# A change to a kernel

A Trainium2 kernel in Tile. Each change is traced through the code before it is run; then its result is given, and at the end why.

## The inputs

From the reference program:

~~~python
D_MODEL = 1024
BATCH = 1
SEQ = 256
DEPTH = 2
GRID_W = 64
HEAD_DIM = 64
BLOCK = 128
A_HEADS = 8
A_KV = 2
B_HEADS = 8
B_KV = 2
WINDOW = 128
C_HEADS = 16
NA_ROWS = 8
NA_COLS = 16
MEM_LEN = 256
M_HEADS = 4
M_HEAD_DIM = 128
MEM_W = M_HEADS * M_HEAD_DIM
REL_BUCKETS = 32
REL_MAX_DIST = 128
ROPE_THETA = 10000.0
EPS = 1e-6
MIX_EVEN = A_HEADS * HEAD_DIM + B_HEADS * HEAD_DIM + MEM_W
MIX_ODD = C_HEADS * HEAD_DIM + MEM_W
SPLIT_EVEN = [A_HEADS * HEAD_DIM, A_KV * HEAD_DIM, A_KV * HEAD_DIM,
              B_HEADS * HEAD_DIM, B_KV * HEAD_DIM, B_KV * HEAD_DIM,
              MEM_W, MIX_EVEN]
SPLIT_ODD = [C_HEADS * HEAD_DIM, C_HEADS * HEAD_DIM, C_HEADS * HEAD_DIM,
             MEM_W, MIX_ODD]
IN_EVEN = sum(SPLIT_EVEN)
IN_ODD = sum(SPLIT_ODD)
N_EVEN = (DEPTH + 1) // 2
N_ODD = DEPTH // 2
DEPTH_2 = 1
ATT_WIDTH = D_MODEL // 2
N_ATT_HEADS = ATT_WIDTH // HEAD_DIM
CONV_WIDTH = D_MODEL - ATT_WIDTH
CONV_K = 3
N_MEM_HEADS = 4
D_FF = 4 * D_MODEL
def setup_inputs(seed=0):
    out = dict(first_inputs(seed))
    for name, value in second_inputs(seed + 1).items():
        if name != "x":
            out[name + "_2"] = value
    return out
def setup_inputs(seed=0):
    import zlib
    import numpy as np
    out = dict(_drawn_inputs(seed))
    spreads = {}
    factors = {'norm_gain': 3.595,
     'mem_norm_gain': 8.0,
     'q_norm_a': 8.0,
     'k_norm_a': 8.0,
     'sink_b': 8.0,
     'g_mix_2': 3.605,
     'g_attn_out_2': 8.0,
     'g_conv_out_2': 8.0,
     'g_xattn_2': 8.0,
     'g_mem_2': 8.0,
     'g_mlp_2': 5.023,
     'g_final_2': 2.737}
    for name, (base, spread) in spreads.items():
        noise = np.random.default_rng([zlib.crc32(name.encode()), seed]).standard_normal(out[name].shape)
        drawn = base * np.exp(spread * noise) if base else spread * noise
        out[name] = __import__('jax').numpy.asarray(drawn.astype(out[name].dtype))
    for name, factor in factors.items():
        out[name] = (out[name] * factor).astype(out[name].dtype)
    return out
~~~

## The kernel

This version passes the check below. Parts that the changes do not touch are left out, as marked.

~~~python
import math
from collections import deque
from contextlib import ExitStack
import numpy as np
import concourse.bass as bass
import concourse.tile as tile
from concourse import mybir
F32 = mybir.dt.float32
F32R = mybir.dt.float32r
AF = mybir.ActivationFunctionType
ALU = mybir.AluOpType
AX = mybir.AxisListType
P = 128
S = 256
D = 1024
KT = D // P
EPS = 1e-6
NEG = -1e30
GAIN_ROWS = {"norm0": 0, "norm1": 8, "memn": 16, "mix": 24, "attn": 32, "conv": 36,
             "xattn": 40, "mem2": 48, "mlp": 56, "convw": 64}
N_GAIN_ROWS = 76
C_ID, C_COS, C_SIN, C_DIL, C_COL, C_END = 0, 128, 256, 384, 640, 704
class Kernel:
    def __init__(self, ctx, tc, a, out):
        self.tc, self.nc, self.a, self.out = tc, tc.nc, a, out
        pool = lambda name, bufs, **k: ctx.enter_context(tc.tile_pool(name=name, bufs=bufs, **k))
        self.base = pool("base", 1)
        self.wp = pool("wp", 4)
        self.wk = pool("wk", 2)
        self.bp = pool("bp", SLOTS)
        self.ps = pool("ps", 2, space=bass.MemoryType.PSUM)
        self.dr = pool("dr", 1, space=bass.MemoryType.DRAM)
        self.n = 0
        self.bg = deque()
        self.credit = 0.0
        self.rate = 0.0
    def name(self, s):
        self.n += 1
        return f"{s}_{self.n}"
    def psum(self, tag, shape=None):
        bufs = {"mm": 4, "sc": 2, "at": 2}[tag]
        return self.ps.tile(shape or [P, 2, S], F32, tag=tag, name=self.name(tag), bufs=bufs)
    def slot(self, shape, name, dtype=F32R):
        return self.bp.tile(shape, dtype, tag="b4", name=self.name(name), bufs=SLOTS)
    def work(self, tag, shape, bufs, dtype=F32):
        return self.wk.tile(shape, dtype, tag=tag, name=self.name(tag), bufs=bufs)
    def later(self, tag, step):
        self.bg.append((tag, step))
    def pace(self):
        self.credit = min(self.credit + self.rate, 2.0)
        while self.credit >= 1.0 and self.bg:
            self.credit -= 1.0
            self.step()
    def flush(self, tag):
        while any(t == tag for t, _ in self.bg):
            self.step()
    def step(self):
        f = self.bg.popleft()[1]
        if f:
            f()
    def consts(self):
        nc, a = self.nc, self.a
        self.x = self.base.tile([P, 2, D], F32, name="x")
        self.c = self.base.tile([P, C_END], F32, name="cst")
        for c in range(2):
            cs = slice(c * 512, (c + 1) * 512)
            nc.sync.dma_start(self.x[:, :, cs], a["x"][0, :, cs].rearrange("(t p) d -> p t d", p=P))
        rows = self.work("p", [N_GAIN_ROWS, P], PB)
        nc.scalar.dma_start(self.c[:, :P], a["const"][:, :P])
        nc.scalar.dma_start(rows, a["gains"])
        nc.scalar.dma_start(self.c[:, P:], a["const"][:, P:])
        self.mhalf = self.base.tile([P, 8], F32, name="mhalf")
        nc.gpsimd.memset(self.mhalf, -0.5)
        self.ones = self.base.tile([P, 1], F32, name="ones")
        nc.gpsimd.memset(self.ones, 1.0)
        self.ident = self.c[:, C_ID:C_ID + P]
        gp = self.psum("at")
        nc.tensor.transpose(gp[:, 0, :N_GAIN_ROWS], rows, self.ident[:N_GAIN_ROWS, :N_GAIN_ROWS])
        self.g = self.base.tile([P, N_GAIN_ROWS], F32, name="gT")
        nc.vector.tensor_copy(self.g, gp[:, 0, :N_GAIN_ROWS])
    def gcol(self, key, k):
        r = GAIN_ROWS[key] + k
        return self.g[:, r:r + 1]
    def rope_tables(self):
        nc, a = self.nc, self.a
        gq = self.base.tile([P, 2, 64], F32, name="gq")
        for i, key in enumerate(("q_norm_a", "k_norm_a")):
            nc.scalar.dma_start(gq[:, i, :], a[key].to_broadcast([P, 64]))
        cos = self.c[:, C_COS:C_COS + 128].rearrange("p (t f) -> p t f", t=2)
        sin = self.c[:, C_SIN:C_SIN + 128].rearrange("p (t f) -> p t f", t=2)
        tab = self.base.tile([P, 2, 2, 2, 64], F32, name="ropetab")
        for i in range(2):
            for t in range(2):
                nc.gpsimd.tensor_tensor(tab[:, i, 0, t, :], cos[:, t, :], gq[:, i, :], ALU.mult)
                gv = gq[:, i, :].rearrange("p (h b c) -> p h b c", h=2, b=2)
                sv = sin[:, t, :].rearrange("p (h b c) -> p h b c", h=2, b=2)
# ... lines 97 to 100 left out
    def window_bias(self):
        nc, a = self.nc, self.a
        self.sink = self.base.tile([P, 2, 8], F32, name="sink")
        nc.scalar.dma_start(self.sink[:, 0, :], a["sink_b"].to_broadcast([P, 8]))
        nc.gpsimd.tensor_scalar(self.sink[:, 1, :], self.sink[:, 0, :], -1.0, None, ALU.mult)
        rb = self.base.tile([33, 8], F32, name="rb")
# ... lines 107 to 112 left out
        nc.tensor.matmul(uf[:8, :], rb, oh, start=True, stop=True)
        us = self.work("tanh", [8, 512], 2)
        nc.scalar.activation(us, uf[:8, :], AF.Copy, scale=-1.0)
        self.wb = self.dr.tile([8, 512], F32, name="wb")
        nc.scalar.dma_start(self.wb, us)
    def load(self, w, r0, nk, c0, n):
        raw = self.wp.tile([P, nk, n], F32, tag="raw", name=self.name("raw"), bufs=3)
        self.nc.sync.dma_start(raw, w[r0:r0 + nk * P, c0:c0 + n].rearrange("(k p) c -> p k c", p=P))
        return raw
    def split(self, src):
        shape = list(src.shape)
        h = self.wp.tile(shape, F32R, tag="wh", name=self.name("wh"), bufs=4)
        l = self.wp.tile(shape, F32R, tag="wl", name=self.name("wl"), bufs=4)
        with self.tc.high_priority(offset=BOOST):
            self.nc.scalar.activation(h, src, AF.Copy)
            self.nc.vector.tensor_tensor(l, src, h.bitcast(F32), ALU.subtract)
        return h, l
    def mm3(self, out, sh, sl, mh, ml, start, stop):
        nc = self.nc
        nc.tensor.matmul(out, sh, mh, start=start, stop=False)
        nc.tensor.matmul(out, sh, ml, start=False, stop=False)
        nc.tensor.matmul(out, sl, mh, start=False, stop=stop)
    def proj_t(self, w, c0, hT, n=256, tag="mm"):
        raw = self.load(w, 0, KT, c0, n)
        po = self.psum(tag)
        for f in range(n // P):
            wh, wl = self.split(raw[:, :, f * P:(f + 1) * P])
            for k in range(KT):
                self.mm3(po[:, f, :], wh[:, k, :], wl[:, k, :], hT(0, k), hT(1, k), k == 0, k == KT - 1)
                if k % 4 == 3:
                    self.pace()
        return po[:, :n // P, :]
    def proj_n(self, pieces, nk, n, hT, banks=None, start=True, stop=True):
        nc = self.nc
        po = banks or [self.psum("mm", [P, 512]) for _ in range(2)]
        for k0, view in pieces:
            wh, wl = self.split(view)
            for t in range(2):
                ts = slice(t * P, (t + 1) * P)
                for j in range(view.shape[1]):
                    k = k0 + j
                    o = po[t][:, :n]
                    xh, xl = hT(0, k)[:, ts], hT(1, k)[:, ts]
                    nc.tensor.matmul(o, xh, wh[:, j, :], start=start and k == 0, stop=False)
                    nc.tensor.matmul(o, xh, wl[:, j, :], start=False, stop=False)
                    nc.tensor.matmul(o, xl, wh[:, j, :], start=False, stop=stop and k == nk - 1)
                self.pace()
        return po
    def wide(self, w, r0, nk, c0, n=512):
        per = 1024 // n
        for k0 in range(0, nk, 4):
            raw = self.load(w, r0 + k0 * P, 4, c0, n)
            for j in range(0, 4, per):
                yield k0 + j, raw[:, j:j + per, :]
    def square_sums(self, src, c, ms):
        for t in range(2):
            junk = self.work("p", [P, 512], PB)
            v = src[:, t, c * 512:(c + 1) * 512]
            if t:
                self.nc.vector.tensor_tensor_reduce(out=junk, in0=v, in1=v, scale=1.0 / D, scalar=0.0, op0=ALU.mult,
                                                    op1=ALU.add, accum_out=ms[:, c, t:t + 1])
            else:
                self.nc.scalar.activation(junk, v, AF.Square, scale=1.0 / 32.0, accum_out=ms[:, c, t:t + 1])
    def rstd(self, ms):
        nc = self.nc
        r = self.work("rstd", [P, 2], 4)
        nc.vector.scalar_tensor_tensor(r, ms[:, 0, :], EPS, ms[:, 1, :], ALU.add, ALU.add)
        nc.gpsimd.tensor_tensor(r, r, self.mhalf[:, :2], ALU.pow)
        return r
    def norm_t(self, src, key, ms=None, scaled=True):
        nc = self.nc
        if scaled:
            if ms is None:
                ms = self.work("ms", [P, 2, 2], 4)
                for c in range(2):
                    self.square_sums(src, c, ms)
            r = self.rstd(ms)
        tiles = [[None, None], [None, None]]
        for c in range(2):
            xn = src[:, :, c * 512:(c + 1) * 512]
            if scaled:
                xn = self.slot([P, 2, 512], "xn", F32)
                for t in range(2):
                    nc.vector.tensor_scalar(xn[:, t, :], src[:, t, c * 512:(c + 1) * 512], r[:, t:t + 1], None,
                                            ALU.mult)
            for l in range(2):
                tiles[l][c] = self.slot([P, 4, S], "hT")
            for k2 in range(2):
                pt = self.psum("at" if k2 else "sc")
                for j in range(2):
                    k = 2 * k2 + j
                    for t in range(2):
                        nc.tensor.transpose(pt[:, j, t * P:(t + 1) * P], xn[:, t, k * P:(k + 1) * P], self.ident)
                for j in range(2):
                    k = 2 * k2 + j
                    g = self.gcol(key, 4 * c + k)
                    h, l = tiles[0][c][:, k, :], tiles[1][c][:, k, :]
                    nc.scalar.activation(h, pt[:, j, :], AF.Copy, scale=g)
                    nc.vector.scalar_tensor_tensor(l, pt[:, j, :], g, h.bitcast(F32), ALU.mult, ALU.subtract)
        return lambda l, k: tiles[l][k // 4][:, k % 4, :]
    def norm_nat(self, gain, ms, after=None):
        nc = self.nc
        gb = self.slot([P, D], "gb", F32)
        nc.gpsimd.dma_start(gb, gain.rearrange("(o d) -> o d", o=1).to_broadcast([P, D]))
        r = self.rstd(ms)
        for c in range(2):
            cs = slice(c * 512, (c + 1) * 512)
            for t in range(2):
                nc.vector.scalar_tensor_tensor(self.x[:, t, cs], self.x[:, t, cs], r[:, t:t + 1], gb[:, cs],
                                               ALU.mult, ALU.mult)
            if after:
                after(c)
    def mem_norm(self, tag, src, key):
        nc = self.nc
        halves = [self.slot([P, 2, 512], "memraw", F32) for _ in range(2)]
        ms = self.work("ms", [P, 2, 2], 4)
        for c in range(2):
            nc.scalar.dma_start(halves[c], src[0, :, c * 512:(c + 1) * 512].rearrange("(t p) c -> p t c", p=P))
        def squares(c):
            for t in range(2):
                junk = self.work("p", [P, 512], PB)
                nc.scalar.activation(junk, halves[c][:, t, :], AF.Square, scale=1.0 / 32.0,
                                     accum_out=ms[:, c, t:t + 1])
        def scale():
            r = self.rstd(ms)
            for c in range(2):
                for t in range(2):
                    nc.vector.tensor_scalar(halves[c][:, t, :], halves[c][:, t, :], r[:, t:t + 1], None, ALU.mult)
        for step in (lambda: squares(0), lambda: squares(1), scale, None, None):
            self.later(tag, step)
        return self.turns(tag, halves, key)
    def norm_later(self, tag, key, ms, idle):
        nc = self.nc
        halves = [None, None]
        def scale():
            r = self.rstd(ms)
            for c in range(2):
                halves[c] = self.slot([P, 2, 512], "xn", F32)
                for t in range(2):
                    nc.vector.tensor_scalar(halves[c][:, t, :], self.x[:, t, c * 512:(c + 1) * 512], r[:, t:t + 1],
                                            None, ALU.mult)
        for step in [scale] + [None] * idle:
            self.later(tag, step)
        return self.turns(tag, halves, key)
    def turns(self, tag, halves, key):
        nc = self.nc
        tiles = [[None, None], [None, None]]
        def turn(c, k2):
            if k2 == 0:
                for l in range(2):
                    tiles[l][c] = self.slot([P, 4, S], "mT")
            pt = self.psum("at")
            for j in range(2):
                k = 2 * k2 + j
                for t in range(2):
                    nc.tensor.transpose(pt[:, j, t * P:(t + 1) * P], halves[c][:, t, k * P:(k + 1) * P], self.ident)
            for j in range(2):
                k = 2 * k2 + j
                g = self.gcol(key, 4 * c + k)
                h, l = tiles[0][c][:, k, :], tiles[1][c][:, k, :]
                nc.scalar.activation(h, pt[:, j, :], AF.Copy, scale=g)
                nc.vector.scalar_tensor_tensor(l, pt[:, j, :], g, h.bitcast(F32), ALU.mult, ALU.subtract)
        for c in range(2):
            for k2 in range(2):
                self.later(tag, lambda c=c, k2=k2: turn(c, k2))
        return lambda l, k: tiles[l][k // 4][:, k % 4, :]
    def hilo(self, h, l, po, scale=1.0):
        nc = self.nc
        nc.scalar.activation(h, po, AF.Copy, scale=scale)
        if scale == 1.0:
            nc.vector.tensor_tensor(l, po, h.bitcast(F32), ALU.subtract)
        else:
            nc.vector.scalar_tensor_tensor(l, po, scale, h.bitcast(F32), ALU.mult, ALU.subtract)
    def q_stack(self, po, scale):
        nc = self.nc
        q = self.slot([P, 4, S], "qs")
        qv = q.rearrange("p (r e) s -> p r e s", e=2)
        lo, up = slice(0, 64), slice(64, 128)
        for e, own, other in ((0, lo, up), (1, up, lo)):
            nc.scalar.activation(qv[own, :, e, :], po[own], AF.Copy, scale=scale)
            nc.vector.scalar_tensor_tensor(qv[other, :, e, :], po[own], scale, qv[own, :, e, :].bitcast(F32),
                                           ALU.mult, ALU.subtract)
        return q
    def k_stack(self, po, pairs=2):
        nc = self.nc
        if pairs == 2:
            ks = [self.slot([P, 4, S], "ks") for _ in range(2)]
        else:
            k = self.slot([P, 2, 2, S], "ks")
            ks = [k[:, 0], k[:, 1]]
        kv = [t.rearrange("p (r e) s -> p r e s", e=2) for t in ks]
        lo, up = slice(0, 64), slice(64, 128)
        for e, own, other in ((0, lo, up), (1, up, lo)):
            nc.scalar.activation(kv[0][own, :, e, :], po[own], AF.Copy)
            nc.vector.tensor_tensor(kv[1][own, :, e, :], po[own], kv[0][own, :, e, :].bitcast(F32), ALU.subtract)
            for l in range(2):
                nc.gpsimd.dma_start(kv[l][other, :, e, :], kv[l][own, :, e, :])
        return ks
    def v_pairs(self, po):
        nc = self.nc
        tiles = [[self.slot([P, 4, 192], "vp") for _ in range(2)] for _ in range(2)]
        for k in range(2):
            for l in range(2):
                nc.gpsimd.memset(tiles[l][k][:, :, 64:128].bitcast(F32), 0.0)
            src = po[k].rearrange("p (r e c) -> p r e c", e=2, c=64)
            h, l = (tiles[l][k].rearrange("p r (b c) -> p r b c", c=64)[:, :, 0::2, :] for l in range(2))
            nc.scalar.activation(h, src, AF.Copy)
            nc.vector.tensor_tensor(l, src, h.bitcast(F32), ALU.subtract)
        return tiles
    def scores_stacked(self, q, kh, kl, spans):
        nc = self.nc
        sc = self.psum("sc")
        for t, (k0, n) in enumerate(spans):
            o = sc[:, t, :n]
            nc.tensor.matmul(o, q[:, t * P:(t + 1) * P], kh[:, k0:k0 + n], start=True, stop=False)
            nc.tensor.matmul(o, q[:, t * P:(t + 1) * P], kl[:, k0:k0 + n], start=False, stop=True)
        return sc
    def scores_full(self, parts):
        sc = self.psum("sc")
        for t in range(2):
            ts = slice(t * P, (t + 1) * P)
            for i, (qh, ql, kh, kl) in enumerate(parts):
                self.mm3(sc[:, t, :], qh[:, ts], ql[:, ts], kh, kl, i == 0, i == len(parts) - 1)
        return sc
    def softmax(self, sc, bias=None, sink=None, causal=False):
        nc = self.nc
        n = [P, S] if causal else [S, S]
        p = self.work("p", [P, 2, S], PB)
        st = self.work("st", [P, 8], 8)
        nmax, ssum, rinv = st[:, 0:2], st[:, 2:4], st[:, 4:6]
        if bias is None:
            nc.vector.tensor_reduce(nmax, sc, AX.X, ALU.max, negate=True)
            src, sign = sc, 1.0
        else:
            for t in range(2):
                nc.vector.tensor_tensor_reduce(out=p[:, t, :n[t]], in0=sc[:, t, :n[t]], in1=bias[t], scale=1.0,
                                               scalar=-NEG, op0=ALU.add, op1=ALU.min, accum_out=nmax[:, t:t + 1])
            if sink is not None:
                nc.vector.tensor_scalar(nmax, nmax, sink[1], None, ALU.min)
            src, sign = p, -1.0
        for t in range(2):
            nc.scalar.activation(p[:, t, :n[t]], src[:, t, :n[t]], AF.Exp, bias=nmax[:, t:t + 1], scale=sign,
                                 accum_out=ssum[:, t:t + 1])
        if sink is not None:
            es = st[:, 6:8]
            nc.scalar.activation(es, nmax, AF.Exp, bias=sink[0])
            nc.vector.tensor_tensor(ssum, ssum, es, ALU.add)
        nc.vector.reciprocal(rinv, ssum)
        return p, rinv
    def weights(self, p, rinv, causal=False):
        nc = self.nc
        n = [P, S] if causal else [S, S]
        pt = self.psum("at")
        ph = self.work("ph", [P, 2, S], PH, F32R)
        pl = self.work("pl", [P, 2, S], PH, F32R)
        for t in range(2):
            nc.vector.tensor_scalar(p[:, t, :n[t]], p[:, t, :n[t]], rinv[:, t:t + 1], None, ALU.mult)
            for k in range(n[t] // P):
                nc.tensor.transpose(pt[:, k, t * P:(t + 1) * P], p[:, t, k * P:(k + 1) * P], self.ident)
        if causal:
            for k in range(2):
                self.hilo(ph[:, k, k * P:], pl[:, k, k * P:], pt[:, k, k * P:])
        else:
            self.hilo(ph, pl, pt)
        return ph, pl
    def pv_pair(self, w0, w1, v0, v1, causal=False):
        nc = self.nc
        po = self.psum("at")
        o = po[:, 0, :]
        first = True
        for e, (w, v) in enumerate(((w0, v0), (w1, v1))):
            ph, pl = w
            for k in range(2):
                q = slice(P, S) if causal and k else slice(0, S)
                last = e == 1 and k == 1
                nc.tensor.matmul(o[:, q], v(0, k), ph[:, k, q], start=first, stop=False)
# ... lines 389 to 392 left out
    def gate_tile(self, w, c0, hT):
        nc = self.nc
        g = self.slot([P, 4, S], "gate", F32)
        for i in range(2):
            po = self.proj_t(w, c0 + i * 256, hT)
            th = self.work("tanh", [P, 2, S], 2)
            nc.scalar.activation(th, po, AF.Tanh, scale=0.5)
            nc.vector.scalar_tensor_tensor(g[:, 2 * i:2 * i + 2, :], th, 1.0, po, ALU.add, ALU.mult)
        return g
    def gated(self, y, f, o, g):
        nc = self.nc
        t = self.work("y", [P, S], 2)
        nc.vector.scalar_tensor_tensor(t, o, 0.5, g[:, f, :], ALU.mult, ALU.mult)
        nc.scalar.activation(y[0][:, f, :], t, AF.Copy)
        nc.vector.tensor_tensor(y[1][:, f, :], t, y[0][:, f, :].bitcast(F32), ALU.subtract)
    def y_tiles(self):
        return [self.slot([P, 4, S], "y" + s) for s in "hl"]
    def out_proj(self, w, r0, y, scale=None, after=None):
        nc = self.nc
        for c in range(2):
            cs = slice(c * 512, (c + 1) * 512)
            po = self.proj_n(self.wide(w, r0, 4, c * 512), 4, 512, lambda l, k: y[l][:, k, :])
            for t in range(2):
                xv = self.x[:, t, cs]
                if scale is None:
                    nc.vector.tensor_tensor(xv, po[t], xv, ALU.add)
                else:
                    nc.vector.scalar_tensor_tensor(xv, po[t], scale[:, t:t + 1], xv, ALU.mult, ALU.add)
            if after:
                after(c)
    def sums(self):
        ms = self.work("ms", [P, 2, 2], 4)
        return ms, lambda c: self.square_sums(self.x, c, ms)
    def mem_k(self, w, memT):
        mk = [self.slot([P, 4, S], "mk") for s in "hl"]
        for i in range(2):
            po = self.proj_t(w, i * 256, memT)
            self.hilo(mk[0][:, 2 * i:2 * i + 2, :], mk[1][:, 2 * i:2 * i + 2, :], po)
        return mk
    def mem_v(self, w, c0, memT):
        mv = [self.slot([P, 2, 512], "mv") for s in "hl"]
        po = self.proj_n(self.wide(w, 0, KT, c0), KT, 512, memT)
        for k in range(2):
            self.hilo(mv[0][:, k, :], mv[1][:, k, :], po[k])
        return mv
    def mem_q(self, w, c0, hT):
        qm = [self.slot([P, 4, S], "qm") for s in "hl"]
        for i in range(2):
            po = self.proj_t(w, c0 + i * 256, hT)
            self.hilo(qm[0][:, 2 * i:2 * i + 2, :], qm[1][:, 2 * i:2 * i + 2, :], po, 128.0 ** -0.5)
        return qm
    def steps(self, tag, first, second, third, n, every):
        for i in range(n + LAG[0] + LAG[1]):
            if i < n:
                self.later(tag, lambda i=i: first(i))
            j = i - LAG[0]
            if 0 <= j < n:
                self.later(tag, lambda j=j: second(j))
            k = j - LAG[1]
            if 0 <= k < n and k % every == every - 1:
                self.later(tag, lambda k=k: third(k // every))
    def mem_heads(self, tag, qm, mk, mv, out):
        ps, ws = {}, {}
        def first(h):
            ps[h] = self.softmax(self.scores_full([(qm[0][:, h, :], qm[1][:, h, :], mk[0][:, h, :], mk[1][:, h, :])]))
        def second(h):
            ws[h] = self.weights(*ps.pop(h))
        def third(h):
            ph, pl = ws.pop(h)
            po = self.psum("at")
            hs = slice(h * P, (h + 1) * P)
            for k in range(2):
                self.mm3(po[:, 0, :], mv[0][:, k, hs], mv[1][:, k, hs], ph[:, k, :], pl[:, k, :], k == 0, k == 1)
            out(h, po[:, 0, :])
        self.steps(tag, first, second, third, 4, 1)
    def pair_heads(self, tag, n, scores, bias, sink, v, out, causal=False):
        ps, ws = {}, {}
        def first(h):
            ps[h] = self.softmax(scores(h), bias and bias(h), sink and sink(h), causal)
        def second(h):
            ws[h] = self.weights(*ps.pop(h), causal)
        def third(r):
            h = 2 * r
            out(r, self.pv_pair(ws.pop(h), ws.pop(h + 1), v(h), v(h + 1), causal))
        self.steps(tag, first, second, third, n, 2)
# ... lines 478 to 480 left out
        def rms(t):
            src = po[t][:, :n * 64]
            sq = self.work("tanh", [P, 512], 2)
            nc.scalar.activation(sq[:, :n * 64], src, AF.Square, scale=0.125)
            ms = self.work("rms", [P, 8], 2)
            nc.vector.tensor_reduce(ms[:, :n], sq[:, :n * 64].rearrange("p (h c) -> p h c", c=64), AX.X, ALU.add)
            rs[t] = self.work("rrs", [P, 8], 4)
            nc.gpsimd.tensor_scalar(rs[t][:, :n], ms[:, :n], EPS, None, ALU.add)
            nc.gpsimd.tensor_tensor(rs[t][:, :n], rs[t][:, :n], self.mhalf[:, :n], ALU.pow)
# ... lines 490 to 509 left out
    def pairs_t(self, zs, r0, n):
        pt = self.psum("at")
        for r in range(n):
            for t in range(2):
                self.nc.tensor.transpose(pt[:, r, t * P:(t + 1) * P], zs[t][:, (r0 + r) * P:(r0 + r + 1) * P],
                                         self.ident)
        return pt[:, :n, :]
    FULL = ((0, S), (0, S))
    def layer_even(self):
# ... lines 519 to 521 left out
        hT = self.norm_t(self.x, "norm0")
        def pieces():
            for k0 in range(0, KT, 2):
                raw = self.wp.tile([P, 2, 384], F32, tag="raw", name=self.name("raw"), bufs=3)
                rs = slice(k0 * P, (k0 + 2) * P)
                for d, c0, n in ((0, 512, 256), (256, 1408, 128)):
                    nc.sync.dma_start(raw[:, :, d:d + n], w_in[rs, c0:c0 + n].rearrange("(k p) c -> p k c", p=P))
                yield k0, raw
        self.tab = self.rope_tables()
        po = self.proj_n(pieces(), KT, 384, hT)
# ... lines 532 to 553 left out
        def vg(v, h):
            c = 0 if h % 2 else 64
            return lambda l, k: v[l][:, k, h // 4, c:c + P]
# ... lines 557 to 580 left out
        def wbias(h):
            w = self.wbias[h // 2][:, h % 2, 0:S]
            return [bass.AP(w.tensor, w.offset + 383 - j0, [list(w.ap[0]), [-1, S]]) for j0 in (P, 0)]
# ... lines 584 to 595 left out
        ms, after = self.sums()
        self.out_proj(w_out, 512, y["b"], after=after)
        return ms
    def heads8(self, tag, w_in, cq, ck, cv, hT, bias, out, causal=False, before=None):
# ... lines 600 to 605 left out
        def scores(h):
            i, j = divmod(h, 4)
            return self.scores_stacked(qs[i][:, j, :], ks[i][0][:, j, :], ks[i][1][:, j, :], spans)
        def vs(h):
            c = 64 if h % 2 else 0
            return lambda l, k: v[l][k][:, h // 2, c:c + P]
        if before:
            before()
        self.pair_heads(tag, 8, scores, bias, None, vs, out, causal)
    def layer_odd(self, ms):
        nc, a = self.nc, self.a
        w_in, w_out = a["w_in_odd"][0], a["w_out_odd"][0]
        self.rate = RATE[4]
        hT = self.norm_later("n", "norm1", ms, IDLE[0])
        mv = self.mem_v(a["w_mem_kv"][1], 512, self.memT)
        self.flush("n")
        self.rate = RATE[1]
        g, y = {}, {}
        out = lambda key: lambda f, o: self.gated(y[key], f, o, g[key])
        qm = self.mem_q(w_in, 3072, hT)
        g["m"] = self.gate_tile(w_in, 4608, hT)
# ... lines 627 to 630 left out
        def biases(gi):
            e = {}
            def bias(h):
                hh = 8 * gi + h
                if h % 4 == 0:
                    raw = self.slot([P, 4, 220], "rpbraw", F32)
                    for rl in range(2):
                        nc.gpsimd.dma_start(raw[rl * 64:(rl + 1) * 64],
                                            bass.AP(rpb.tensor, rpb.offset + hh * 465 + 76 + 31 * rl,
                                                    [[1, 64], [465, 4], [1, 220]]))
                    for j in range(4):
                        if j % 2 == 0:
                            e[h + j] = self.slot([P, 2, 6, 64], "rpbe", F32)
                        e[h + j] = e[h + j - j % 2]
                        w = bass.AP(raw.tensor, raw.offset + 220 * j + 218, [list(raw.ap[0]), [-31, 6], [-1, 64]])
                        nc.gpsimd.tensor_tensor(e[h + j][:, j % 2], col.unsqueeze(1).to_broadcast([P, 6, 64]), w,
                                                ALU.subtract)
                b = e[h][:, h % 2].rearrange("p j c -> p (j c)")
                return [b[:, 128:384], b[:, 0:256]]
            return bias
        self.mem2T = self.mem_norm("mem2", a["mem_2"], "mem2")
        for gi in range(2):
            key = f"c{gi}"
            y[key] = self.y_tiles()
            def gate(key=key, gi=gi):
                g[key] = self.gate_tile(w_in, 3584 + 512 * gi, hT)
            self.heads8(key, w_in, 512 * gi, 1024 + 512 * gi, 2048 + 512 * gi, hT, biases(gi), out(key), before=gate)
            if gi == 0:
                self.flush("m")
                self.out_proj(w_out, 1024, y["m"])
        self.flush("c0")
        self.out_proj(w_out, 0, y["c0"])
        self.k2 = [self.mem_k(a["w_kv_mem_2"], self.mem2T)]
        self.flush("c1")
        ms, after = self.sums()
        self.out_proj(w_out, 512, y["c1"], after=after)
        ms2, after = self.sums()
        self.later("n", lambda: self.norm_nat(a["final_norm_gain"], ms, after))
        return ms2
    def token_rms(self, sq):
        nc = self.nc
        s = self.work("y", [P, S], 2)
        nc.vector.tensor_reduce(s, sq.rearrange("p r s -> p s r"), AX.X, ALU.add)
        po = self.psum("at")
        for t in range(2):
            nc.tensor.matmul(po[:, 0, t:t + 1], s[:, t * P:(t + 1) * P], self.ones, start=True, stop=True)
        r = self.work("rstd", [P, 2], 4)
        nc.vector.tensor_scalar(r, po[:, 0, 0:2], EPS, None, ALU.add)
        nc.gpsimd.tensor_tensor(r, r, self.mhalf[:, :2], ALU.pow)
        return r
    def mixer(self, ms):
        nc, a = self.nc, self.a
        w_in, w_out = a["w_in_2"], a["w_out_2"]
        inv = 1.0 / math.sqrt(512.0)
        mem2T = self.mem2T
        self.rate = RATE[5]
        hT = self.norm_later("n", "mix", ms, IDLE[1])
        self.k2.append(self.mem_k(a["w_kv_mem_2"][:, 512:], mem2T))
        self.flush("n")
        self.rate = RATE[2]
        dil = self.c[:, C_DIL:C_DIL + 256]
        b = [dil[:, 128:256], dil]
        m, sq = {}, {}
        for key in ("attn", "conv"):
            m[key] = self.y_tiles()
            sq[key] = self.slot([P, 4, S], "sq", F32)
        def finish(key, f, o):
            gc = self.gcol(key, f)
            h, l = (t[:, f, :] for t in m[key])
            nc.scalar.activation(h, o, AF.Copy, scale=gc)
            nc.vector.scalar_tensor_tensor(l, o, gc, h.bitcast(F32), ALU.mult, ALU.subtract)
            nc.scalar.activation(sq[key][:, f, :], o, AF.Square, scale=inv)
        self.heads8("d", w_in, 0, 512, 1024, hT, lambda h: b, lambda f, o: finish("attn", f, o), True)
        for i in range(2):
            cgp = self.proj_t(w_in, 2048 + 256 * i, hT)
            cg = self.work("tanh", [P, 2, S + 2], 2)
            nc.scalar.copy(cg[:, :, :S], cgp)
            xcp = self.proj_t(w_in, 2560 + 256 * i, hT)
            u = self.work("tanh", [P, 2, S + 2], 2)
            nc.gpsimd.memset(u[:, :, 0:2], 0.0)
            nc.vector.tensor_tensor(u[:, :, 2:], xcp, cg[:, :, :S], ALU.mult)
            bgp = self.proj_t(w_in, 1536 + 256 * i, hT)
            for f in range(2):
                ff = 2 * i + f
                acc = self.work("y", [P, S], 2)
                tap = lambda j: self.gcol("convw", 4 * j + ff)
                nc.vector.tensor_scalar(acc, u[:, f, 0:S], tap(0), None, ALU.mult)
                for j in (1, 2):
                    nc.vector.scalar_tensor_tensor(acc, u[:, f, j:j + S], tap(j), acc, ALU.mult, ALU.add)
                cv = self.work("y", [P, S], 2)
                nc.vector.tensor_tensor(cv, bgp[:, f, :], acc, ALU.mult)
                finish("conv", ff, cv)
        rc = self.token_rms(sq["conv"])
        self.out_proj(w_out, 512, [t for t in m["conv"]], rc)
        self.flush("d")
        ra = self.token_rms(sq["attn"])
        ms, after = self.sums()
        self.out_proj(w_out, 0, m["attn"], ra, after)
        return ms
    def cross(self, ms):
        nc, a = self.nc, self.a
        self.rate = RATE[6]
        hT = self.norm_later("n", "xattn", ms, IDLE[2])
        self.v2 = [self.mem_v(a["w_kv_mem_2"], D, self.mem2T), None]
        self.flush("n")
        self.rate = RATE[3]
        y = [self.y_tiles(), self.y_tiles()]
        qs, ps, ws = {}, {}, {}
        def first(h):
            q, kk, f0 = qs.pop(h), self.k2[h // 2], 2 * (h % 2)
            ps[h] = self.softmax(self.scores_full([(q[:, 0, f, :], q[:, 1, f, :], kk[0][:, f0 + f, :],
                                                    kk[1][:, f0 + f, :]) for f in range(2)]))
        def second(h):
            ws[h] = self.weights(*ps.pop(h))
        def third(h):
            f0 = 2 * (h % 2)
            ph, pw = ws.pop(h)
            po = self.psum("at")
            vh, vl = self.v2[h // 2]
            for f in range(2):
                fs = slice(P * (f0 + f), P * (f0 + f + 1))
                for k in range(2):
                    self.mm3(po[:, f, :], vh[:, k, fs], vl[:, k, fs], ph[:, k, :], pw[:, k, :], k == 0, k == 1)
            yh, yl = (t[:, f0:f0 + 2, :] for t in y[h // 2])
            self.hilo(yh, yl, po)
        for h in range(4):
            if h == 2:
                self.v2[1] = self.mem_v(a["w_kv_mem_2"], D + 512, self.mem2T)
            po = self.proj_t(a["w_q_mem_2"], 256 * h, hT)
            q = self.slot([P, 2, 2, S], "q2")
            self.hilo(q[:, 0], q[:, 1], po, 1.0 / 16.0)
            qs[h] = q
            self.later(f"x{h // 2}", lambda h=h: first(h))
            self.later(f"x{h // 2}", lambda h=h: second(h))
            self.later(f"x{h // 2}", lambda h=h: third(h))
        self.flush("x0")
        self.out_proj(a["w_o_mem_2"], 0, y[0])
        self.flush("x1")
        ms, after = self.sums()
        self.out_proj(a["w_o_mem_2"], 512, y[1], after=after)
        return ms
    def mlp(self, ms):
        nc, a = self.nc, self.a
        hT = self.norm_t(self.x, "mlp", None, False)
        r = self.rstd(ms)
        r2 = self.work("rstd", [P, 2], 4)
        nc.vector.tensor_tensor(r2, r, r, ALU.mult)
        acc = [[self.psum("mm", [P, 512]) for _ in range(2)] for _ in range(2)]
        ms, after = self.sums()
        NS = 8
        gb = self.slot([P, D], "gb", F32)
        nc.gpsimd.dma_start(gb, a["g_final_2"].rearrange("(o d) -> o d", o=1).to_broadcast([P, D]))
        xg = [self.slot([P, 2, 512], "xg", F32) for _ in range(2)]
        def up(s):
            t = self.y_tiles()
            for i in range(2):
                po = self.proj_t(a["w_up_2"], 512 * s + 256 * i, hT, tag="sc" if i else "at")
                r = self.work("tanh", [P, 2, S], 2)
                nc.scalar.activation(r, po, AF.Relu)
                q = self.work("p", [P, 2, S], PB)
                nc.scalar.activation(q, r, AF.Square)
                self.hilo(t[0][:, 2 * i:2 * i + 2, :], t[1][:, 2 * i:2 * i + 2, :], q)
            return t
        def down(s, t):
            for c in range(2):
                self.proj_n(self.wide(a["w_down_2"], 512 * s, 4, 512 * c), 4, 512, lambda l, k: t[l][:, k, :],
                            banks=acc[c], start=s == 0, stop=s == NS - 1)
                if s == NS - 1:
                    for tt in range(2):
                        xv = self.x[:, tt, 512 * c:512 * c + 512]
                        nc.vector.scalar_tensor_tensor(xv, acc[c][tt], r2[:, tt:tt + 1], xv, ALU.mult, ALU.add)
                    after(c)
                    for tt in range(2):
                        cs = slice(512 * c, 512 * c + 512)
                        nc.vector.tensor_tensor(xg[c][:, tt, :], self.x[:, tt, cs], gb[:, cs], ALU.mult)
        t = up(0)
        for s in range(NS):
            t2 = up(s + 1) if s + 1 < NS else None
            down(s, t)
            t = t2
        r = self.rstd(ms)
        for c in range(2):
            for tt in range(2):
                v = xg[c][:, tt, :]
                if tt:
                    nc.scalar.activation(v, v, AF.Copy, scale=r[:, tt:tt + 1])
                else:
                    nc.vector.tensor_scalar(v, v, r[:, tt:tt + 1], None, ALU.mult)
                nc.sync.dma_start(self.out[0, tt * P:(tt + 1) * P, 512 * c:512 * c + 512], v)
    def run(self, upto=99):
        a = self.a
        self.consts()
        ms = self.layer_even()
        if upto > 1:
            ms = self.layer_odd(ms)
        if upto > 2:
            ms = self.mixer(ms)
        if upto > 3:
            ms = self.cross(ms)
        def store(c):
            cs = slice(512 * c, 512 * c + 512)
            self.nc.sync.dma_start(self.out[0, :, cs].rearrange("(t p) d -> p t d", p=P), self.x[:, :, cs])
        if upto > 4:
            self.mlp(ms)
        else:
            for c in range(2):
                store(c)
BOOST = 100
LAG = (2, 2)
SLOTS = 25
PB = 4
PH = 4
IDLE = [1, 1, 1]
RATE = [0.8, 0.8, 0.8, 0.8, 1.0, 1.0, 1.0]
# ... lines 845 to 851 left out
    cr, sr, cc, sc = (fn(x.astype(np.float64)).astype(f) for x in (ar, ac) for fn in (np.cos, np.sin))
# ... lines 853 to 860 left out
    mult = ((d >= 0) & (d <= 128)).astype(int) + ((d >= 0) & (d % 4 == 0)) + ((d >= 0) & (d % 16 == 0))
# ... lines 862 to 864 left out
    cs = np.clip(qc - 8, 0, 48)
# ... lines 866 to 879 left out
def gain_rows(given):
    names = ["norm_gain", "mem_norm_gain", "g_mix_2", "g_attn_out_2", "g_conv_out_2", "g_xattn_2", "g_mem_2", "g_mlp_2",
             "conv_w_2"]
    return np.concatenate([np.asarray(given[n]).reshape(-1, P) for n in names])
def reversed_tables(rpb):
    return np.ascontiguousarray(rpb.reshape(16, 465)[:, ::-1])
_INS = ["x", "mem", "norm_gain", "mem_norm_gain", "w_in_even", "w_out_even", "q_norm_a", "k_norm_a", "sink_b",
# ... lines 887 to 889 left out
def kernel(**inputs):
# ... lines 891 to 898 left out
    for n, v in given.items():
        arrays[f"in_{n}_dram"] = v
        args[n] = nc.dram_tensor(f"in_{n}_dram", v.shape, mybir.dt.from_np(v.dtype), kind="ExternalInput").ap()
    out = nc.dram_tensor("out_0_dram", (1, S, D), F32, kind="ExternalOutput").ap()
# ... lines 903 to 907 left out
~~~

## The check

Each version is built for the chip and then run in the instruction-level simulator with its race detector on. The run must end, and the outputs must be finite and agree with the reference within bounds. A version can fail by a data race, a semaphore race, a deadlock, NaN or inf, wrong values, a read of memory that it has not written, or a refusal by the build. The simulator fills memory that was never written with NaN and refuses most reads of bytes that still belong to an earlier tile. Tile gives a tile its slot at its first write; tiles of one tag take their slots in the order in which the code first writes them, while other ready work may be reordered; a deadlock over slots is found when the kernel is built.

## Change 1, to the kernel above

~~~diff
--- before.py
+++ after.py
@@ -38,8 +38,7 @@
         self.n += 1
         return f"{s}_{self.n}"
     def psum(self, tag, shape=None):
-        bufs = {"mm": 4, "sc": 2, "at": 2}[tag]
-        return self.ps.tile(shape or [P, 2, S], F32, tag=tag, name=self.name(tag), bufs=bufs)
+                return self.ps.tile(shape or [P, 2, S], F32, tag=tag, name=self.name(tag), bufs=4)
     def slot(self, shape, name, dtype=F32R):
         return self.bp.tile(shape, dtype, tag="b4", name=self.name(name), bufs=SLOTS)
     def work(self, tag, shape, bufs, dtype=F32):
@@ -167,7 +166,7 @@
     def square_sums(self, src, c, ms):
         for t in range(2):
             junk = self.work("p", [P, 512], PB)
-            v = src[:, t, c * 512:(c + 1) * 512]
+            v = src[:, t, :]
             if t:
                 self.nc.vector.tensor_tensor_reduce(out=junk, in0=v, in1=v, scale=1.0 / D, scalar=0.0, op0=ALU.mult,
                                                     op1=ALU.add, accum_out=ms[:, c, t:t + 1])
@@ -185,7 +184,7 @@
             if ms is None:
                 ms = self.work("ms", [P, 2, 2], 4)
                 for c in range(2):
-                    self.square_sums(src, c, ms)
+                    self.square_sums(src[:, :, c * 512:(c + 1) * 512], c, ms)
             r = self.rstd(ms)
         tiles = [[None, None], [None, None]]
         for c in range(2):
@@ -198,7 +197,7 @@
             for l in range(2):
                 tiles[l][c] = self.slot([P, 4, S], "hT")
             for k2 in range(2):
-                pt = self.psum("at" if k2 else "sc")
+                pt = self.psum("at")
                 for j in range(2):
                     k = 2 * k2 + j
                     for t in range(2):
@@ -210,18 +209,38 @@
                     nc.scalar.activation(h, pt[:, j, :], AF.Copy, scale=g)
                     nc.vector.scalar_tensor_tensor(l, pt[:, j, :], g, h.bitcast(F32), ALU.mult, ALU.subtract)
         return lambda l, k: tiles[l][k // 4][:, k % 4, :]
-    def norm_nat(self, gain, ms, after=None):
+    def norm_twice(self, tag, gain, key, idle):
         nc = self.nc
         gb = self.slot([P, D], "gb", F32)
         nc.gpsimd.dma_start(gb, gain.rearrange("(o d) -> o d", o=1).to_broadcast([P, D]))
-        r = self.rstd(ms)
-        for c in range(2):
+        halves = [self.slot([P, 2, 512], "xg", F32) for _ in range(2)]
+        ms, ms2 = (self.work("ms", [P, 2, 2], 4) for _ in range(2))
+        def after(c):
             cs = slice(c * 512, (c + 1) * 512)
+            self.square_sums(self.x[:, :, cs], c, ms)
             for t in range(2):
-                nc.vector.scalar_tensor_tensor(self.x[:, t, cs], self.x[:, t, cs], r[:, t:t + 1], gb[:, cs],
-                                               ALU.mult, ALU.mult)
-            if after:
-                after(c)
+                nc.vector.tensor_tensor(halves[c][:, t, :], self.x[:, t, cs], gb[:, cs], ALU.mult)
+            self.square_sums(halves[c], c, ms2)
+        def scale():
+            r = self.rstd(ms)
+            v = self.work("rstd", [P, 2], 4)
+            nc.vector.tensor_tensor(v, ms2[:, 0, :], ms2[:, 1, :], ALU.add)
+            r2 = self.work("rstd", [P, 2], 4)
+            nc.vector.tensor_tensor(r2, r, r, ALU.mult)
+            nc.vector.tensor_tensor(r2, r2, v, ALU.mult)
+            nc.vector.tensor_scalar(r2, r2, EPS, None, ALU.add)
+            nc.gpsimd.tensor_tensor(r2, r2, self.mhalf[:, :2], ALU.pow)
+            nc.vector.tensor_tensor(r2, r2, r, ALU.mult)
+            for c in range(2):
+                for t in range(2):
+                    nc.scalar.activation(self.x[:, t, c * 512:(c + 1) * 512], halves[c][:, t, :], AF.Copy,
+                                         scale=r[:, t:t + 1])
+                    nc.vector.tensor_scalar(halves[c][:, t, :], halves[c][:, t, :], r2[:, t:t + 1], None, ALU.mult)
+        def go():
+            for step in [scale] + [None] * idle:
+                self.later(tag, step)
+            return self.turns(tag, halves, key)
+        return after, go
     def mem_norm(self, tag, src, key):
         nc = self.nc
         halves = [self.slot([P, 2, 512], "memraw", F32) for _ in range(2)]
@@ -321,14 +340,14 @@
         return tiles
     def scores_stacked(self, q, kh, kl, spans):
         nc = self.nc
-        sc = self.psum("sc")
+        sc = self.psum("at")
         for t, (k0, n) in enumerate(spans):
             o = sc[:, t, :n]
             nc.tensor.matmul(o, q[:, t * P:(t + 1) * P], kh[:, k0:k0 + n], start=True, stop=False)
             nc.tensor.matmul(o, q[:, t * P:(t + 1) * P], kl[:, k0:k0 + n], start=False, stop=True)
         return sc
     def scores_full(self, parts):
-        sc = self.psum("sc")
+        sc = self.psum("at")
         for t in range(2):
             ts = slice(t * P, (t + 1) * P)
             for i, (qh, ql, kh, kl) in enumerate(parts):
@@ -422,7 +441,7 @@
                 after(c)
     def sums(self):
         ms = self.work("ms", [P, 2, 2], 4)
-        return ms, lambda c: self.square_sums(self.x, c, ms)
+        return ms, lambda c: self.square_sums(self.x[:, :, c * 512:(c + 1) * 512], c, ms)
     def mem_k(self, w, memT):
         mk = [self.slot([P, 4, S], "mk") for s in "hl"]
         for i in range(2):
@@ -662,11 +681,9 @@
         self.out_proj(w_out, 0, y["c0"])
         self.k2 = [self.mem_k(a["w_kv_mem_2"], self.mem2T)]
         self.flush("c1")
-        ms, after = self.sums()
+        after, go = self.norm_twice("n", a["final_norm_gain"], "mix", IDLE[1])
         self.out_proj(w_out, 512, y["c1"], after=after)
-        ms2, after = self.sums()
-        self.later("n", lambda: self.norm_nat(a["final_norm_gain"], ms, after))
-        return ms2
+        return go()
     def token_rms(self, sq):
         nc = self.nc
         s = self.work("y", [P, S], 2)
@@ -678,13 +695,12 @@
         nc.vector.tensor_scalar(r, po[:, 0, 0:2], EPS, None, ALU.add)
         nc.gpsimd.tensor_tensor(r, r, self.mhalf[:, :2], ALU.pow)
         return r
-    def mixer(self, ms):
+    def mixer(self, hT):
         nc, a = self.nc, self.a
         w_in, w_out = a["w_in_2"], a["w_out_2"]
         inv = 1.0 / math.sqrt(512.0)
         mem2T = self.mem2T
         self.rate = RATE[5]
-        hT = self.norm_later("n", "mix", ms, IDLE[1])
         self.k2.append(self.mem_k(a["w_kv_mem_2"][:, 512:], mem2T))
         self.flush("n")
         self.rate = RATE[2]
@@ -784,7 +800,7 @@
         def up(s):
             t = self.y_tiles()
             for i in range(2):
-                po = self.proj_t(a["w_up_2"], 512 * s + 256 * i, hT, tag="sc" if i else "at")
+                po = self.proj_t(a["w_up_2"], 512 * s + 256 * i, hT, tag="at")
                 r = self.work("tanh", [P, 2, S], 2)
                 nc.scalar.activation(r, po, AF.Relu)
                 q = self.work("p", [P, 2, S], PB)
~~~

### Trace

1. The hunks, in order.
 - `psum`: the dictionary 4/2/2 becomes `bufs=4` for every tag. The `return` sits deeper but is the only body statement.
 - `square_sums`: `v` is now `src[:, t, :]`, so the caller slices.
 - `norm_t`: passes a 512-column slice, and its transposes use tag "at" only.
 - `norm_nat` is replaced by `norm_twice`, with b4 tiles `gb` and `halves`, two "ms" tiles and three "rstd" tiles.
 - `scores_stacked` and `scores_full`: "sc" becomes "at".
 - `sums`: passes the slice.
 - `layer_odd`: calls `norm_twice` before `out_proj` and returns `go()`.
 - `mixer`: takes `hT` and drops `norm_later`.
 - `mlp`: `up` projects into "at" only.

2. `psum`. One statement at a deeper indent is legal Python, because the next line returns to the level of `def`. A tile `[P, 2, S]` in F32 is 2*256*4 = 2048 bytes, one bank. `[P, 512]` is also one bank. Tags "mm" and "at" at four each make 8 banks, exactly the 16 KiB per partition that the Trainium skill's PSUM page gives. Does any "sc" tile remain, which would add four banks? The printed uses were in `norm_t`, `scores_stacked`, `scores_full` and `mlp.up`, and all four are changed. `consts`, `weights`, `pv_pair`, `turns`, `pairs_t`, `token_rms` and both `third` functions of `mem_heads` and `cross` use "at". The allocation of `uf` in `window_bias` is left out, as are parts of `layer_even` and of the rope code. No claim is made about them. In the printed lines the sum is 8.

3. Can the merged tag run out of slots in a cycle? The first writes go in code order. For head i, `first(i)` takes an "at" tile for scores and `softmax` reads it at once into `p`. `second(i-2)` then takes `pt`, and `hilo` empties it. `third` takes `po` and hands it to `out`.
 At i=0 only one such tile is in use. At i=4 the order is scores 4, `pt` for 2, and, when the pair is complete, `po`. Each tile's last reader is written before the next "at" tile is asked for. At the last trips only `pt` and `po` remain. The live count in code order is 1 against 4 slots.

4. Could a reader of an "at" tile be stuck on another pool? `softmax` needs a "p" slot. At `first(i)` the tiles p(i-1) and p(i-2) are held and p(i) makes three of `PB = 4`. `second(i-2)` comes next and frees one. `weights` needs "ph" and "pl": w(j), w(j-1) and, before `third`, w(j-2) and w(j-3) can be held.
 With `every`=2, k=j-2 must be odd. Step j=3 writes w3 while w0 to w2 are held, four of `PH = 4`, and then `third(0)` with k=1 frees w0 and w1. Step j=4 then holds w2, w3 and w4. This count does not depend on the PSUM tag. No cycle is formed.

5. `mlp.up` uses `tag="at"` for both i. `proj_t` calls `pace` while `po` is open. Would a queued step take "at" tiles meanwhile? `cross` ends with `self.flush("x0")` and `self.flush("x1")`, and its "n" steps were flushed earlier, so `bg` is empty and `pace` does nothing. One `po` is open, read by the Relu, then the next. `acc` holds the four "mm" banks and `up` does not touch them. `norm_t` before it opens one `pt` at a time. Closed.

6. `square_sums` slices. `sums` hands over `self.x[:, :, c*512:(c+1)*512]`, so `src[:, t, :]` is [P, 512], as `junk` is. `norm_t` does the same. `norm_twice` passes `self.x[:, :, cs]` and `halves[c]`, itself [P, 2, 512]. Is any slice taken twice? `halves[c]` has only 512 columns and is not sliced again. All shapes are 512 wide.

7. `norm_twice`, the writes. `gb` is written by the gpsimd DMA before its first read. In `out_proj`, c=0: both t of `self.x[:, t, cs]` are updated, then `after(0)` writes ms[:, 0, 0:2], `halves[0]` and ms2[:, 0, 0:2]. With c=1 it writes the other columns. All four columns of each "ms" tile are therefore written before `scale` reads them, since `go()` is called after `out_proj` returns.

8. The arithmetic. The old path gave x' = x*r*g, with r = (mean x² + EPS)^-0.5, and the next norm scaled x' by (mean x'² + EPS)^-0.5. The new path has h = x*g and v = mean h², since both engines scale: Square with 1/32 gives 1/1024, and the reduce uses 1/D. Mean x'² equals r²v. The code forms r*r, times v, plus EPS, power -0.5 through `mhalf[:, :2]`, times r. So `halves * r2` equals x' times its rstd, and `self.x = h*r` equals x'. Does `rstd` alter `ms` so that v is affected? It writes only its own `r`, and v reads `ms2`. The values agree up to rounding.

9. Order inside `scale`. ScalarE reads `halves[c][:, t, :]` into `self.x`, and VectorE then overwrites the same slice in place. This write after read crosses engines. The framework tracks both accesses of the tile and makes VectorE wait. In the same way the overwrite of `self.x` follows the squares and products that read it. The in-place `r2` chain passes from VectorE to gpsimd and back, also tracked. The operands are F32 SBUF tiles starting at partition 0, so the input quadrants match, and gpsimd touches no PSUM.

10. Slots. "rstd" has 4: r, v and r2 are three. "ms" has 4: ms and ms2 are two, and the tiles of the previous layers are already used up. For b4, at the `gb` write the live tiles are y["c1"] (2) and `mem2T` (4), with `k2[0]` (2). Adding `gb` and `halves` makes 11 of 25. The four "mT" tiles and `k2[1]` bring it to 17 at most. Creation order equals first-write order: `gb`, `halves[0]`, `halves[1]`, and `out_proj` takes no b4 tile between them. Junk in "p" is released at once.

11. When does `mixer` see the result? `go` queues `scale`, `[None] * 1`, and four turns under "n". `self.k2.append(self.mem_k(...))` paces them, and `self.flush("n")` would run any that are left before `heads8` calls `hT`. `self.x` is next updated by `out_proj(w_out, 512, ...)`, after that flush. `run` passes the returned function positionally to `mixer(self, hT)`. The removed `norm_nat` has no other printed caller. `norm_later` remains defined for its other users.

12. Weighing. The riskiest new access is the in-place scaling of `halves` after ScalarE's read of it, closed by tracked dependencies. Next is the shared "at" tag, closed by step 3: each tile is read out before the next is requested. The bank total is 8 on the printed lines, and the hidden `uf` allocation leaves doubt, as do the left out parts of `layer_even` and of the rope code. No fault was found, so the forecast is a pass.

Verdict before the run: it passes the check (chance of passing: 88 in 100).

### Result

The version passed the check.

## Why change 1 passed

A near version read memory that it had not written, or went out of bounds:

~~~text
RuntimeError: Attempt to read data for sbuf tensor ms_814_4748 (id: 638) accessed memory that's potentially conflicting with
  - ms_3_88 (line 45, 
~~~

From that version to this one:

~~~diff
--- before.py
+++ after.py
@@ -237,7 +237,9 @@
                                          scale=r[:, t:t + 1])
                     nc.vector.tensor_scalar(halves[c][:, t, :], halves[c][:, t, :], r2[:, t:t + 1], None, ALU.mult)
-        for step in [scale] + [None] * idle:
-            self.later(tag, step)
-        return after, self.turns(tag, halves, key)
+        def go():
+            for step in [scale] + [None] * idle:
+                self.later(tag, step)
+            return self.turns(tag, halves, key)
+        return after, go
     def mem_norm(self, tag, src, key):
         nc = self.nc
@@ -680,7 +682,7 @@
         self.k2 = [self.mem_k(a["w_kv_mem_2"], self.mem2T)]
         self.flush("c1")
-        after, hT = self.norm_twice("n", a["final_norm_gain"], "mix", IDLE[1])
+        after, go = self.norm_twice("n", a["final_norm_gain"], "mix", IDLE[1])
         self.out_proj(w_out, 512, y["c1"], after=after)
-        return hT
+        return go()
     def token_rms(self, sq):
         nc = self.nc
~~~

The fragile point is when `scale` is issued relative to the writes of `ms`. `out_proj` calls `proj_n`, and `proj_n` calls `self.pace()`, which pops queued steps. Here `go()` queues `[scale] + [None] * idle` and the turns only at `return go()`. By then `out_proj` has run `after(0)` and `after(1)`, so all columns of `ms`, `ms2` and `halves` are written.

The near version queued those steps inside `norm_twice`, before `out_proj`. `flush("c1")` had emptied the queue, since it pops in order and `mem2` was queued earlier, so `scale` stood at its head. For c=0, `wide` gives two pieces and each piece paces twice: four calls at rate 0.8. The credit is never negative, so it reaches 1.0 by the second call at the latest (0.8, then 1.6, from zero), and `scale` is written before `after(0)`. Its `self.rstd(ms)` then reads a tile with no write.

The message names that read: `ms_814_4748`, in conflict with the earlier tile `ms_3_88`. The deciding rule is that a tile must be written in code order before it is read. It comes from the code's queue and the message. The other risk, "sc" merged into "at", closes at four plus four banks, since each "at" tile's readers are written before the next request.

The trace in hindsight. Step 7 decided it: all columns are written "since `go()` is called after `out_proj` returns". Step 11 adds when the queue drains. Neither says that `pace` inside `out_proj` would otherwise run `scale` early, so the danger was closed without being named. Recounted: 8 banks, 11 then 17 of 25 b4 slots, three of `PB = 4` and four of `PH = 4` all hold. Step 2 left the allocation of `uf` and parts of `layer_even` and of the rope code open; the pass settles that doubt for the build and the simulator. Chip behaviour: not run.

To carry over. When normalisation steps move into a paced queue, check that they are queued only after every call that both paces the queue and writes the statistics they read.
